# A change to a kernel

A Trainium2 kernel in Tile. Each change is traced through the code before it is run; then its result is given, and at the end why.

## The inputs

From the reference program:

~~~python
D_MODEL = 1024
BATCH = 1
SEQ = 256
DEPTH = 2
CTX_LEN = 256
GRID_W = 64
M_WIDTH = D_MODEL // 2
M_HEAD_DIM = 128
M_HEADS = M_WIDTH // M_HEAD_DIM
N_WIDTH = D_MODEL - M_WIDTH
N_HEAD_DIM = 64
N_HEADS = N_WIDTH // N_HEAD_DIM
MIX_WIDTH = M_WIDTH + N_WIDTH
G_COLS = 4 * M_HEADS
Q_COLS = 2 * M_WIDTH + N_WIDTH
KV_COLS = 2 * M_WIDTH + G_COLS + 2 * N_WIDTH
N_IN = Q_COLS + KV_COLS
CONV_WIDTH = 3
CHUNK = 128
WIN_H = 8
WIN_W = 16
ROPE_AXIS_DIM = M_HEAD_DIM // 2
ROPE_BASE = 10000.0
N_EXPERTS = 16
N_GROUPS = 4
EXPERTS_PER_GROUP = N_EXPERTS // N_GROUPS
TOP_K = 2
MOE_D_FF = 512
NORM_EPS = 1e-6
F_BIAS_LO = 3.0
F_BIAS_HI = 6.0
kernel_name = "hybrid_mlstm_natten_grouped_moe_dit"
_drawn_inputs = setup_inputs
def setup_inputs(seed: int = 0) -> dict:
    key = jax.random.key(seed)
    ks = jax.random.split(key, 24)
    f32 = jnp.float32
    def nrm(k, shape, s):
        return jax.random.normal(k, shape, f32) * s
    gate_base = jnp.concatenate([jnp.zeros((M_HEADS,), f32), jnp.linspace(F_BIAS_LO, F_BIAS_HI, M_HEADS),
                                 jnp.zeros((M_HEADS,), f32), jnp.linspace(F_BIAS_LO, F_BIAS_HI, M_HEADS)])
    return {
        "x": nrm(ks[0], (BATCH, SEQ, D_MODEL), 1.0),
        "c": nrm(ks[1], (BATCH, D_MODEL), 1.0),
        "ctx": nrm(ks[2], (BATCH, CTX_LEN, D_MODEL), 1.0),
        "c_ctx": nrm(ks[3], (D_MODEL,), 1.0),
        "ada_w": nrm(ks[4], (DEPTH, D_MODEL, 6 * D_MODEL), 0.5 * D_MODEL ** -0.5),
        "ada_b": nrm(ks[5], (DEPTH, 6 * D_MODEL), 0.02),
        "norm1_w": 1.0 + nrm(ks[6], (DEPTH, D_MODEL), 0.02),
        "w_in": nrm(ks[7], (DEPTH, D_MODEL, N_IN), D_MODEL ** -0.5),
        "conv_w": nrm(ks[8], (DEPTH, CONV_WIDTH, 2 * M_WIDTH), CONV_WIDTH ** -0.5),
        "conv_b": nrm(ks[9], (DEPTH, 2 * M_WIDTH), 0.02),
        "gate_b": gate_base[None, :] + nrm(ks[10], (DEPTH, G_COLS), 0.1),
        "mnorm_w": 1.0 + nrm(ks[11], (DEPTH, M_WIDTH), 0.02),
        "rpb": nrm(ks[12], (DEPTH, N_HEADS, 2 * WIN_H - 1, 2 * WIN_W - 1), 0.1),
        "w_out": nrm(ks[13], (DEPTH, MIX_WIDTH, D_MODEL), MIX_WIDTH ** -0.5),
        "norm2_w": 1.0 + nrm(ks[14], (DEPTH, D_MODEL), 0.02),
        "router_w": nrm(ks[15], (D_MODEL, N_EXPERTS), D_MODEL ** -0.5),
        "router_b": nrm(ks[16], (N_EXPERTS,), 0.01),
        "exp_w1": nrm(ks[17], (DEPTH, N_EXPERTS, D_MODEL, MOE_D_FF), D_MODEL ** -0.5),
        "exp_w3": nrm(ks[18], (DEPTH, N_EXPERTS, D_MODEL, MOE_D_FF), D_MODEL ** -0.5),
        "exp_w2": nrm(ks[19], (DEPTH, N_EXPERTS, MOE_D_FF, D_MODEL), MOE_D_FF ** -0.5),
        "final_norm_w": 1.0 + nrm(ks[20], (D_MODEL,), 0.02),
    }
def setup_inputs(seed=0):
    import zlib
    import numpy as np
    out = dict(_drawn_inputs(seed))
    spreads = {}
    factors = {'norm1_w': 8.0, 'conv_b': 44.52, 'mnorm_w': 5.593, 'rpb': 8.0, 'final_norm_w': 8.817}
    for name, (base, spread) in spreads.items():
        noise = np.random.default_rng([zlib.crc32(name.encode()), seed]).standard_normal(out[name].shape)
        drawn = base * np.exp(spread * noise) if base else spread * noise
        out[name] = jnp.asarray(drawn.astype(out[name].dtype))
    for name, factor in factors.items():
        out[name] = (out[name] * factor).astype(out[name].dtype)
    return out
~~~

## The kernel

This version passes the check below. Parts that the changes do not touch are left out, as marked.

~~~python
import itertools
from contextlib import ExitStack
import numpy as np
import concourse.bass as bass
import concourse.tile as tile
from concourse import mybir
from concourse.bass import ds
F32 = mybir.dt.float32
F32R = mybir.dt.float32r
BF = mybir.dt.bfloat16
I32 = mybir.dt.int32
AF = mybir.ActivationFunctionType
# ... lines 13 to 16 left out
P = 128
D = 1024
KT = D // P
# ... lines 20 to 24 left out
NE = 16
# ... lines 26 to 29 left out
T2, T4 = 8, 3
# ... lines 31 to 54 left out
def alternate(a, b):
    gens = [a, b]
    while gens:
        g = gens.pop(0)
        if next(g, None):
            gens.append(g)
# ... lines 61 to 64 left out
class Stream:
# ... lines 66 to 68 left out
    def preload(self, n):
        while n and self.units:
            self.raws.append(self.K.load(self.units.pop(0)))
            n -= 1
    def next(self, ahead=None):
        ahead = self.ahead if ahead is None else ahead
        while len(self.parts) < 1 + ahead and (self.raws or self.units):
            if not self.raws:
                self.preload(1)
            self.parts.append(self.K.split(self.raws[0], 2 * self.q))
# ... lines 79 to 82 left out
class Kernel:
# ... lines 84 to 120 left out
        slots = self.work.tile([P, 512], F32, name="slots_f", tag="t2", bufs=T2)[:, :P]
        nc.gpsimd.iota(slots, pattern=[[1, P]], base=0, channel_multiplier=0,
                       allow_small_or_imprecise_dtypes=True)
        self.slots = p.tile([P, P], F32, name="slots")
# ... lines 125 to 142 left out
    def load_x(self, g):
        self.nc.sync.dma_start(self.X[:, g], self.a["x" if g > 1 else "ctx"][g % 2 * P:(g % 2 + 1) * P])
# ... lines 145 to 147 left out
        t = pool.tile([P, 4, 512], F32, name="raw").rearrange("p a b -> p (a b)")
        (queue or self.nc.sync).dma_start(t, src)
        return t.rearrange("p (k n) -> p k n", n=n)
    def split(self, raw, k, n=2):
        pool = self.hilos[self.nhilo % len(self.hilos)]
        self.nhilo += 1
        hi = pool.tile([P, 2, 512], F32R, name="whi")
        lo = pool.tile([P, 2, 512], F32R, name="wlo")
        self.nc.scalar.copy(hi[:, :n], raw[:, k:k + n])
        self.nc.vector.tensor_tensor(lo[:, :n], raw[:, k:k + n], hi[:, :n].bitcast(F32), op=ALU.subtract)
        return hi, lo
    def ps(self, dt=F32):
        return self.psum.tile([P, 512], dt, name="ps")
# ... lines 161 to 165 left out
    def ada_bias(self, l, c, n, step):
# ... lines 167 to 169 left out
        self.nc.sync.dma_start(b[0:2 * n], bass.AP(tensor=src.tensor, offset=src.offset + l * 6 * D + c * 512,
# ... lines 171 to 179 left out
    def ada_norm1(self, l, out, raws):
# ... lines 181 to 187 left out
        A = self.pers.tile([P, KT, 2], F32, name=f"n1A{l}")
        out[l] = (A, S)
        for half in range(2):
# ... lines 191 to 212 left out
    def ada_rows(self, l):
# ... lines 214 to 222 left out
        ps = acc
        nc.tensor.matmul(ps[:32], self.selrow, part, start=True, stop=True)
        nc.scalar.copy(self.mods[:32], ps[:32])
# ... lines 226 to 228 left out
        ps = self.ps()
# ... lines 230 to 232 left out
    def rstd(self, src, n, width, name):
        nc = self.nc
        ss = self.work.tile([P, 16], F32, name="ss" + name)
        junk = self.work.tile([P, 1024], F32, name="junk", tag="t4", bufs=T4)
# ... lines 237 to 242 left out
    def rstd_row(self, g):
        nc = self.nc
        ss = self.work.tile([P, 4], F32, name="n2q", bufs=4)
        junk = self.work.tile([P, 1024], F32, name="junk", tag="t4", bufs=T4)
        for half in range(2):
            s = slice(half * 512, (half + 1) * 512)
            self.squared = nc.scalar.activation(junk[:, s], self.X[:, g, s], AF.Square, accum_out=ss[:, half:half + 1])
        nc.vector.tensor_scalar(ss[:, 2:3], ss[:, 0:1], 1.0 / D, EPS, op0=ALU.mult, op1=ALU.add)
        self.summed = nc.vector.scalar_tensor_tensor(ss[:, 2:3], ss[:, 1:2], 1.0 / D, ss[:, 2:3], op0=ALU.mult,
# ... lines 252 to 254 left out
    def norm1_T(self, r_, use, rows=None):
# ... lines 256 to 258 left out
        for i in range(2):
            r = rows[i] if rows else self.rstd_row(g0 + i)
            xs.append([self.work.tile([P, 512], F32, name="xs", tag="t2", bufs=T2) for _ in range(2)])
            nc.vector.tensor_scalar(xs[i][0], self.X[:, g0 + i, :512], r, None, op0=ALU.mult)
            nc.scalar.mul(xs[i][1], self.X[:, g0 + i, 512:], r)
# ... lines 264 to 271 left out
    def norm1_mod(self, l, k, r_, src):
        nc = self.nc
        A, S = self.ada_out[l]
# ... lines 275 to 319 left out
    def proj_gates(self, l, out):
        nc = self.nc
        v8 = lambda t: t.rearrange("p a b -> p (a b)")[:, :KT * P].rearrange("p (k m) -> p k m", k=KT)
        w = v8(self.raw.tile([P, 4, 512], F32, name="raw"))
        nc.sync.dma_start(w, self.a["w_gates"][l])
        yield True
        hi = v8(self.hilo.tile([P, 2, 512], F32R, name="whi"))
        lo = v8(self.hilo.tile([P, 2, 512], F32R, name="wlo"))
        nc.scalar.copy(hi, w)
        nc.vector.tensor_tensor(lo, w, hi.bitcast(F32), op=ALU.subtract)
        ps = self.ps()
        out.append(ps)
# ... lines 332 to 337 left out
    def conv(self, l, accs, dst, ctx, k_side):
        nc, w = self.nc, self.work
        g0 = 0 if ctx else 1
        Y = []
        for i, ps in enumerate(accs):
# ... lines 343 to 350 left out
            Y.append(y)
        yield True
        for i, y in enumerate(Y):
# ... lines 354 to 369 left out
    def gates(self, l, got):
        nc, w, m = self.nc, self.work, self.mix
        ps = got[0]
        gb = w.tile([64, 2], F32, name="gb")
        nc.gpsimd.dma_start(gb, self.a["gate_cols"][l])
        I = w.tile([P, 512], F32, name="gI", tag="t2", bufs=T2)[:64]
# ... lines 376 to 380 left out
        nc.scalar.copy(I[0:4], ps[0:4])
        nc.scalar.copy(v2(I[32:36]), v(ps[32:36]))
        nc.scalar.copy(Fr[0:4], ps[64:68])
        nc.scalar.copy(v2(Fr[32:36]), v(ps[96:100]))
        R = 36
        I, Fr = I[:R], Fr[:R]
# ... lines 387 to 420 left out
        nc.scalar.copy(WI[:R], wf)
        nc.vector.tensor_tensor(WI[64:64 + R], wf, WI[:R].bitcast(F32), op=ALU.subtract)
        yield True
        at = w.tile([P, 512], F32, name="gat", tag="t2", bufs=T2)[:64]
        nc.gpsimd.memset(at, 0.0)
        nc.scalar.copy(at[0:4], a[0:4])
        nc.scalar.copy(v2(at[32:36]), v(a[32:36]))
# ... lines 428 to 432 left out
        yield "rows"
# ... lines 434 to 451 left out
    def mlstm_head(self, h, lat_only):
# ... lines 453 to 455 left out
        tiles = (2, 3) if lat_only else (0, 1, 2, 3)
# ... lines 457 to 459 left out
        for d in range(2):
# ... lines 461 to 469 left out
            DT.append(dt)
# ... lines 471 to 473 left out
            WT.append(wt)
# ... lines 475 to 479 left out
            WB.append(wb)
# ... lines 481 to 490 left out
        for d in range(2):
            kw = w.tile([P, 4, P], F32, name="kw", tag="t2", bufs=T2)
            nc.vector.tensor_tensor(kw, pk.rearrange("p (g t) -> p g t", g=4), bcast(WT[d], [P, 4, P]), op=ALU.mult)
            KW.append(kw)
# ... lines 495 to 497 left out
        for d in range(2):
# ... lines 499 to 509 left out
            CS.append(C)
# ... lines 511 to 539 left out
    def attention(self, l, tiles, done):
# ... lines 541 to 543 left out
        def scores(g, i):
            lat = g >= 2
            n, s = 512 if lat else 256, slice(g * P, (g + 1) * P)
            if i == 0:
                st[g] = [w.tile([P, 8], F32, name="asum"), None]
            if lat and i % 2 == 0:
                self.B = w.tile([P, 64, 4, 4], F32, name="rpbt", tag="t4", bufs=T4)
# ... lines 551 to 562 left out
            for j in range(2):
                h, S = 2 * i + j, psS[j]
                if lat:
# ... lines 566 to 571 left out
                nc.vector.tensor_reduce(mx, S[:, :n], axis=AX.X, op=ALU.max, negate=True)
                p = w.tile([P, 512], F32, name="pr", tag="t2", bufs=T2)
                nc.scalar.activation(p[:, :n], S[:, :n], AF.Exp, bias=mx, accum_out=st[g][0][:, h:h + 1])
                out.append(p)
            return out
        def turn(g, i, ps):
# ... lines 578 to 580 left out
            for j, p in enumerate(ps):
# ... lines 582 to 585 left out
                (nc.vector.tensor_copy if j and i % 2 else nc.scalar.copy)(t[:, :n], pT[:, :n])
                out.append(t)
# ... lines 588 to 608 left out
        ps, ts = {}, {}
# ... lines 610 to 617 left out
    def transposed(self, src, dst_hi, dst_lo, s, full=None):
        nc = self.nc
        n = src.shape[1] // P
        for kg in range(0, n, 4):
# ... lines 622 to 626 left out
            nc.scalar.copy(dst_hi[:, kg:kg + m, s], p3)
            nc.vector.tensor_tensor(dst_lo[:, kg:kg + m, s], p3, dst_hi[:, kg:kg + m, s].bitcast(F32),
                                    op=ALU.subtract)
    def mixer(self, l):
        nc, tc, a = self.nc, self.tc, self.a
        last = l == DEPTH - 1
        tiles = (2, 3) if last else (0, 1, 2, 3)
        tok = slice(256, 512) if last else slice(0, 512)
        mp = lambda n, side=None: tc.tile_pool(name=f"{n}{l}", bufs=1, side=side, reuse_waits="tile")
        with mp("mixA") as m:
# ... lines 637 to 658 left out
            with mp("mixN") as mn:
# ... lines 660 to 675 left out
                fill = chain(self.proj_T(st, tok, ev_nq), self.proj_T(st, slice(0, 512), ev_nk),
                             self.proj_tok(st, range(4), lambda g, ps: nc.scalar.copy(self.nv[:, g], ps)))
# ... lines 678 to 696 left out
                def mo():
# ... lines 698 to 704 left out
                    mt.extend((m.tile([P, KT, 512], F32R, name="hh"), m.tile([P, KT, 512], F32R, name="hl")))
# ... lines 706 to 708 left out
                def natt_done(g, pO, pR):
                    s = slice(g * P, (g + 1) * P)
                    r = self.work.tile([P, 512], F32, name="nrs", tag="t2", bufs=T2)
                    nc.scalar.copy(r, pR)
# ... lines 713 to 715 left out
                    nc.scalar.copy(mt[0][:, 4:8, s], t3)
# ... lines 717 to 731 left out
    def mixer_front(self, l, got, pg, st, tok):
# ... lines 733 to 745 left out
        def conv(acc, dst, ctx, k_side):
            convs.append(self.conv(l, acc, dst, ctx, k_side))
# ... lines 748 to 750 left out
        v = self.proj_tok(st, range(4), lambda g, ps: nc.scalar.copy(
            self.vt[:, g, :, 0:128], ps.rearrange("p (h e) -> p h e", h=4)))
        if l == 0:
            def xT(k, r_):
                return (self.qT, self.kT)[k // 4][:, k % 4:k % 4 + 2, slice(0, 256) if r_ else slice(256, 512)]
            def keep(r_):
                return lambda k, p3: (nc.scalar.copy if k % 4 else nc.vector.tensor_copy)(xT(k, r_), p3)
# ... lines 758 to 805 left out
        rows = False
        for _ in q:
            rows = rows or next(gates) == "rows"
        for i, _ in enumerate(k):
            if i == 0:
                next(convs[0])
            for _ in range(l + 1):
                rows = rows or next(gates) == "rows"
        while not rows:
            rows = next(gates) == "rows"
# ... lines 816 to 828 left out
    def out_proj(self, l, tiles, mh, ml, pool):
# ... lines 830 to 839 left out
        def add(half, g, acc):
            t = self.work.tile([P, 512], F32, name="ypr", tag="t2", bufs=T2)
            nc.vector.tensor_tensor(t, acc, mb[int(g < 2)], op=ALU.mult)
            x = self.X[:, g, half * 512:(half + 1) * 512]
            nc.vector.tensor_tensor(x, x, t, op=ALU.add)
        def square(half, g):
            junk = self.work.tile([P, 512], F32, name="junk2", tag="t2", bufs=T2)
            nc.scalar.activation(junk, self.X[:, g, half * 512:(half + 1) * 512], AF.Square,
# ... lines 848 to 851 left out
        def mod2(half):
            for r in kinds:
                mb[r] = pool.tile([P, 512], F32, name=f"mb{r}")
                nc.scalar.copy(mb[r], self.mod_bcast(self.mods, 2, half, r))
# ... lines 856 to 902 left out
    def open_right(self, name, l, bufs):
        p = self.tc.tile_pool(name=f"{name}{l}", bufs=bufs, side="right", reuse_waits="tile")
        self.right.append(p)
# ... lines 906 to 909 left out
    def zero_rows(self):
        nc = self.nc
        self.yd = self.dram.tile([2 * T, D], F32, name="yd")
# ... lines 913 to 916 left out
    def norm2_cols(self, l, tiles):
# ... lines 918 to 923 left out
        self.A2 = {r: self.X[:, 0] if l else m.tile([P, D], F32, name=f"A2{r}") for r in kinds}
        self.S2 = {r: self.X[:, 1] if l else m.tile([P, D], F32, name=f"S2{r}") for r in kinds}
        if l:
            self.h2h = m.tile([P, nt, D], F32R, name="h2h")
            self.h2l = m.tile([P, nt, D], F32R, name="h2l")
        else:
            self.hd = self.dram.tile([nt * P, D], F32, name="hd")
# ... lines 931 to 934 left out
        for r in kinds:
            nc.gpsimd.dma_start(self.A2[r], self.row_bcast("norm2_w", l * D, D))
# ... lines 937 to 941 left out
        A = m.tile([P, KT, 2], F32, name="A2c")
        S = m.tile([P, KT, 2], F32, name="S2c")
        for half in range(2):
# ... lines 945 to 964 left out
    def norm2_mods(self, r):
        nc = self.nc
        for half in range(2):
# ... lines 968 to 970 left out
            nc.scalar.copy(self.S2[r][:, s], self.mod_bcast(self.mods, 3, half, r))
    def norm2_turn(self, g, kg):
        nc = self.nc
        pt = self.ps()
        for j in range(4):
            k = kg * 4 + j
            nc.tensor.transpose(pt[:, j * P:(j + 1) * P], self.X[:, g, k * P:(k + 1) * P], self.ident)
        hT = self.work.tile([P, 4, P], F32, name="h2T", tag="t2", bufs=T2)
        self.turned = (nc.scalar.copy if kg else nc.vector.tensor_copy)(hT, pt.rearrange("p (k t) -> p k t", k=4))
        self.h2T[g, kg] = hT
    def norm2_logits(self, l, g, kg):
# ... lines 982 to 992 left out
        nc.vector.tensor_scalar(q[:, 0:1], self.ss2[:, 0, g:g + 1], 1.0 / D, EPS, op0=ALU.mult, op1=ALU.add)
        nc.vector.scalar_tensor_tensor(q[:, 1:2], self.ss2[:, 1, g:g + 1], 1.0 / D, q[:, 0:1], op0=ALU.mult, op1=ALU.add)
# ... lines 995 to 1001 left out
    def norm2_rows(self, l, g):
        nc, w = self.nc, self.work
        r, i = int(g < 2), g - 2 if l else g
        h2 = w.tile([P, D], F32, name="h2", tag="t4", bufs=T4)
        for half in range(2):
            s = slice(half * 512, (half + 1) * 512)
            spare = g == 3 and half == 1 or g == 2 and l == 0
            if spare:
                nc.scalar.mul(h2[:, s], self.X[:, g, s], self.r2[:, g:g + 1])
                nc.gpsimd.tensor_tensor(h2[:, s], h2[:, s], self.A2[r][:, s], op=ALU.mult)
            else:
                nc.vector.scalar_tensor_tensor(h2[:, s], self.X[:, g, s], self.r2[:, g:g + 1], self.A2[r][:, s],
# ... lines 1014 to 1016 left out
        if l:
            nc.scalar.copy(self.h2h[:, i], h2)
# ... lines 1019 to 1036 left out
    def load_rows(self, u):
# ... lines 1038 to 1042 left out
        rows = []
        for i, n in enumerate(("whi", "wlo")):
            t = pool.tile([P, 2, 512], F32, name=n)
            self.nc.sync.dma_start(t.rearrange("p k n -> p (k n)"), u[:, i * 1024:(i + 1) * 1024])
            rows += [t[:, 0], t[:, 1]]
        return rows
    def prefetch(self, n, queue=None):
        while len(self.loaded) < n:
# ... lines 1051 to 1053 left out
            self.loaded.append(self.load_rows(u) if self.whole else self.load(u, queue))
# ... lines 1055 to 1058 left out
    def moe(self, l):
        nc, tc, a = self.nc, self.tc, self.a
        tiles = (2, 3) if l else (0, 1, 2, 3)
        nt = len(tiles)
        with tc.tile_pool(name=f"moe{l}", bufs=1, reuse_waits="tile") as m, \
                tc.tile_pool(name=f"moe2{l}", bufs=2, reuse_waits="tile") as m2, \
# ... lines 1065 to 1081 left out
            self.mb5, self.side = {}, []
            def mod5():
                for r in ((0,) if l else (1, 0)):
                    self.mb5[r] = self.X[:, 0] if l else self.moeA.tile([P, D], F32, name="S20" if r else "S21")
                    for half in range(2):
                        nc.scalar.copy(self.mb5[r][:, half * 512:(half + 1) * 512],
# ... lines 1088 to 1110 left out
    def route_tile(self, l, i):
# ... lines 1112 to 1117 left out
        V.tensor_reduce(mx, lg, axis=AX.X, op=ALU.max, negate=True)
# ... lines 1119 to 1126 left out
        V.tensor_reduce(gs, pr, axis=AX.X, op=ALU.max)
        V.tensor_reduce(gm, gs, axis=AX.X, op=ALU.max)
        V.scalar_tensor_tensor(key[:, 0:4], gs, gm, self.rank16[:, 0:4], op0=ALU.is_equal, op1=ALU.mult)
        V.tensor_reduce(k1, key[:, 0:4], axis=AX.X, op=ALU.max)
# ... lines 1131 to 1133 left out
        for j in range(2):
            c = t("col2", [2])
            V.tensor_reduce(c[:, 0:1], sel, axis=AX.X, op=ALU.max)
            V.scalar_tensor_tensor(key, sel, c[:, 0:1], self.rank16, op0=ALU.is_equal, op1=ALU.mult)
            V.tensor_reduce(c[:, 1:2], key, axis=AX.X, op=ALU.max)
# ... lines 1139 to 1143 left out
        if not l:
            nc.scalar.mul(R["val"][:, i, :, 0], O, self.tokp[:, i:i + 1])
            nc.scalar.copy(R["val"][:, i, 1, 1], O[:, 1])
        G = nc.gpsimd
# ... lines 1148 to 1153 left out
    def route_slots(self, l, i):
# ... lines 1155 to 1158 left out
        else:
            both = self.moeA.tile([P, 2, NE], F32, name="rt_both", bufs=2)
            V.tensor_tensor(both, R["O"][:, i], bcast(self.earlier(i)[:, None, :], [P, 2, NE]), op=ALU.mult)
            V.tensor_reduce(R["slot"][:, i], both, axis=AX.X, op=ALU.add)
# ... lines 1163 to 1199 left out
    def count(self):
# ... lines 1201 to 1206 left out
        V.tensor_reduce(cm, pp, axis=AX.X, op=ALU.max)
# ... lines 1208 to 1216 left out
    def expert_in(self, x, acc):
        nc = self.nc
        acc.extend((self.ps(), self.ps()))
# ... lines 1220 to 1243 left out
    def expert_out(self, aT, py, start, stop):
        nc = self.nc
        ah, al = aT
        w2 = self.take(2)
        for half in range(2):
            for k2 in range(2):
                hi, lo = self.split(w2[half], k2 * 2)
                for kk in range(2):
                    k = k2 * 2 + kk
                    nc.tensor.matmul(py[half], ah[:, k], hi[:, kk], start=start and k == 0, stop=False)
                    nc.tensor.matmul(py[half], al[:, k], hi[:, kk], start=False, stop=False)
                    nc.tensor.matmul(py[half], ah[:, k], lo[:, kk], start=False, stop=stop and k == 3)
                self.aside()
    def aside(self):
        if self.side and next(self.side[0], None) is None:
            self.side.pop(0)
    def pipeline(self, x_of, gate_of, done, per, between=None):
        gens, accs = {}, {}
        def begin(e):
            accs[e] = []
            gens[e] = self.expert_in(x_of(e), accs[e])
            next(gens[e])
        begin(0)
        run(gens[0])
        for e in range(NE):
            if e + 1 < NE:
                begin(e + 1)
            aT = self.expert_act(accs[e], gate_of(e), 1 if e + 1 < NE else 2)
            if between and e + 1 == NE:
                between()
            if e % per == 0:
                py = [self.ps(), self.ps()]
            self.expert_out(aT, py, e % per == 0, e % per == per - 1)
            if e + 1 < NE:
                run(gens[e + 1])
            if e % per == per - 1:
                done(e, py)
    def experts(self, l, nt, R, hd, yd, mod5):
        nc, tc, m, m2 = self.nc, self.tc, self.m, self.m2
        ntok = nt * P
        idx, d = self.dispatch()
        XG = [self.moeA.tile([P, D], F32, name=n) for n in ("A20", "S20", "A21")]
        for x in XG:
            nc.gpsimd.memset(x, 0.0)
        scats = []
        gat = lambda e: self.gather(hd, idx[:, 0, e:e + 1], ntok, XG[e % 3]) if e < NE else None
        gat(0)
        gat(1)
        held = self.routed, self.turned
        self.count()
        with tc.issue_after(self.routed_mm.ins), tc.issue_after(self.routed.ins):
            run(self.fill)
        self.overflow(l, nt, R, hd, yd)
        oht = R["oh"].bitcast(F32)
        Y, kept, lat, halves = {}, [], {}, [slice(0, 512), slice(512, 1024)]
        def x_of(e):
            gat(e + 2)
            x = []
            for half in halves:
                x.append([m2.tile([P, 4, P], F32R, name=n, bufs=3) for n in ("xh", "xl")])
                self.transposed(XG[e % 3][:, half], *x[-1], slice(0, P))
            return x
        def done(e, py):
            if e == NE - 1:
                return combine(py)
            if e == NE - 2:
                return first(py)
            y = self.work.tile([P, D], F32, name="y", tag="t4", bufs=T4)
            for half in range(2):
                nc.scalar.copy(y[:, half * 512:(half + 1) * 512], py[half])
            sc = self.scatter(yd, idx[:, 1, e:e + 1], ntok, y)
            for o in scats:
                self.tc.declare_no_dep(sc.ins, o.ins, reason="other rows")
            scats.append(sc)
            if e == NE - 3:
                self.prefetch(6)
                with tc.issue_after(sc.ins):
                    self.prefetch(8, nc.gpsimd)
                mod5()
                for j in range(2):
                    for i in range(nt):
# ... lines 1325 to 1360 stand in the diff
            self.lat_rows = [self.rstd_row(g) for g in (2, 3)]
            self.lat_done = self.squared, self.summed, self.powed
# ... lines 1363 to 1375 stand in the diff
        nc, tc, m, m2 = self.nc, self.tc, self.m, self.m2
        V, X = nc.vector, self.X
        halves = [slice(0, 512), slice(512, 1024)]
        G, W, A, Y = {}, {}, {}, {}
        slots1 = m.tile([P, 2, B], F32, name="slots1")
        V.tensor_scalar(slots1, self.slots.rearrange("p (b s) -> p b s", b=2), 1.0, None, op0=ALU.add)
        def gather(ps, n, k, oh, b, es):
            i = 0
            for src in (self.h2h, self.h2l):
                for j in range(nt):
                    nc.tensor.matmul(ps[:, n], src[:, j, k * P:(k + 1) * P],
                                     oh[:, j, b, es].rearrange("p e s -> p (e s)"), start=i == 0,
                                     stop=i == 2 * nt - 1, skip_group_check=True)
                    i += 1
        def group(g):
            oh = m2.tile([P, nt, 2, 4, B], F32R, name="goh")
            og = m2.tile([P, nt, 4, B], F32, name="gog")
            for i in range(nt):
                for e in range(4):
                    self.routed = V.tensor_scalar(oh[:, i, :, e], slots1, R["sg"][:, i, 4 * g + e:4 * g + e + 1], None,
                                                  op0=ALU.is_equal)
            yield True
            xT = m2.tile([P, KT, 4, B], F32, name="xT")
            for k in range(0, KT, 2):
                ps = self.ps()
                for kk in range(2):
                    gather(ps, slice(kk * 256, kk * 256 + 256), k + kk, oh, 0, slice(0, 4))
                (nc.scalar.copy if k % 4 else V.tensor_copy)(xT[:, k:k + 2],
                                                             ps.rearrange("p (k e s) -> p k e s", k=2, e=4))
                yield True
            for i in range(nt):
                nc.gpsimd.tensor_tensor(og[:, i], oh[:, i, 1].bitcast(F32),
                                        bcast(R["gate"][:, i, 4 * g:4 * g + 4, None], [P, 4, B]), op=ALU.mult)
            two = lambda i, pr: oh[:, i, 0, 2 * pr:2 * pr + 2].rearrange("p e s -> p (e s)").bitcast(F32)
            ps = self.ps()
            for pr in range(2):
                for i in range(nt):
                    nc.tensor.matmul(ps[:, 4 * pr:4 * pr + 4], two(i, pr), R["gate"][:, i, 4 * g:4 * g + 4],
                                     start=i == 0, stop=i == nt - 1, skip_group_check=True)
            gate = m2.tile([P, 2, 4], F32, name="ggate")
            V.tensor_copy(gate, ps[:, 0:8].rearrange("p (r e) -> p r e", r=2))
            ps = self.ps()
            oht = m2.tile([P, 2, nt, P], F32R, name="goht")
            for pr in range(2):
                for i in range(nt):
                    j = pr * nt + i
                    nc.tensor.transpose(ps[:, j * P:(j + 1) * P], two(i, pr), self.ident)
            nc.scalar.copy(oht, ps.rearrange("p (r i t) -> p r i t", r=2, i=nt))
            G[g] = oh, og, xT, oht, gate
            yield True
        def pair(o, k, x, wa, wb, n):
            for c, wt in ((0, wa), (B, wb)):
                nc.tensor.matmul(o[c:c + B], x, wt, start=k == 0, stop=k == n - 1, tile_position=(0, c),
                                 skip_group_check=True)
        def inner(x, w, ks, ps, odd=0):
            for k in ks:
                pair(ps, k, x(k), w[2 * (k // 4) + 1 - odd][k % 4], w[2 * (k // 4) + odd][k % 4], KT)
        def act(ps, odd=0, gate=None):
            a, b = slice(odd * B, odd * B + B), slice(B - odd * B, 2 * B - odd * B)
            s = self.work.tile([P, 512], F32, name="s1", tag="t2", bufs=T2)
            nc.scalar.activation(s[a], ps[b], AF.Silu)
            if gate is None:
                V.tensor_tensor(s[a], ps[a], s[a], op=ALU.mult)
            else:
                V.scalar_tensor_tensor(s[a], ps[a], gate[a], s[a], op0=ALU.mult, op1=ALU.mult)
            return s[a], self.ident[a, a]
        def turn(s, ident):
            pt = self.ps()
            for j in range(4):
                nc.tensor.transpose(pt[:, j * B:(j + 1) * B], s[:, j * P:(j + 1) * P], ident)
            aT = m2.tile([P, 4, B], F32, name="aT")
            nc.scalar.copy(aT, pt[:, :4 * B].rearrange("p (k s) -> p k s", k=4))
            return aT
        def outer(aT, w):
            py = self.ps()
            for k in range(4):
                pair(py, k, aT[:, k], w[4][k], w[5][k], 4)
            return py
        def rows(y, py):
            for c, s in zip((0, B), halves):
                V.tensor_tensor(y[:, s], py[c:c + B], self.mb5[0][c:c + B, s], op=ALU.mult)
        def extra(e):
# ... lines 1458 to 1463 left out
            nc.scalar.copy(x, ps.rearrange("p (k s) -> p k s", k=KT))
# ... lines 1465 to 1471 left out
            nc.scalar.copy(oht, ps[:B, :nt * P])
            y = self.work.tile([P, D], F32, name="y", tag="t4", bufs=T4)[:B]
            rows(y, outer(aT, W[e]))
            for i in range(nt):
                for h, s in enumerate(halves):
                    nc.tensor.matmul(acc[i][h], oht[:, i * P:(i + 1) * P], y[:, s], start=False, stop=False,
                                     skip_group_check=True)
        def combine(n, last=False):
            oht = G[n // 2][3][:, n % 2]
            for i in range(nt):
                for h, s in enumerate(halves):
                    if last:
                        nc.tensor.matmul(acc[i][h], oht[:, i].bitcast(F32), Y[n][:, s], start=False, stop=True,
                                         skip_group_check=True)
                    else:
                        for part in Y[n]:
                            nc.tensor.matmul(acc[i][h], oht[:, i], part[:, s], start=False, stop=False,
                                             skip_group_check=True)
        def parts(n):
            t = Y[n]
            yh = self.work.tile([P, D], F32R, name="gyh", tag="t4", bufs=T4)
            yl = self.work.tile([P, D], F32R, name="gyl", tag="t4", bufs=T4)
            nc.scalar.copy(yh, t)
            V.tensor_tensor(yl, t, yh.bitcast(F32), op=ALU.subtract)
            Y[n] = yh, yl
        def final(i, x):
            ss = self.work.tile([P, 4], F32, name="n2q", bufs=4)
            o = [self.work.tile([P, 512], F32, name="fin", tag="t2", bufs=T2) for _ in range(2)]
            for h, s in enumerate(halves):
                junk = self.work.tile([P, 512], F32, name="junk2", tag="t2", bufs=T2)
                nc.scalar.activation(junk, x[h], AF.Square, accum_out=ss[:, h:h + 1])
                V.tensor_tensor(o[h], x[h], X[:, 1, s], op=ALU.mult)
            V.tensor_scalar(ss[:, 2:3], ss[:, 0:1], 1.0 / D, EPS, op0=ALU.mult, op1=ALU.add)
            V.scalar_tensor_tensor(ss[:, 2:3], ss[:, 1:2], 1.0 / D, ss[:, 2:3], op0=ALU.mult, op1=ALU.add)
# ... lines 1506 to 1508 left out
            for h, s in enumerate(halves):
# ... lines 1510 to 1515 left out
        acc = [[self.ps() for _ in halves] for _ in range(nt)]
        for i in range(nt):
            for h, s in enumerate(halves):
                nc.tensor.matmul(acc[i][h], self.ident, X[:, 2 + i, s], start=True, stop=False, skip_group_check=True)
# ... lines 1520 to 1523 left out
        nc.gpsimd.dma_start(X[:, 1], self.row_bcast("final_norm_w", 0, D))
# ... lines 1525 to 1527 left out
        for e in range(NE):
# ... lines 1529 to 1535 left out
            if e % 4 == 0 and e + 4 < NE:
                self.side.append(group(e // 4 + 1))
# ... lines 1538 to 1545 left out
            if not odd:
                Y[n] = self.work.tile([P, D], F32, name="yp", tag="t4", bufs=T4)
            py = outer(aT, W.pop(e))
            rows(Y[n][odd * B:odd * B + B], py)
# ... lines 1550 to 1559 left out
        for i in range(nt):
            for h, s in enumerate(halves):
                (V.tensor_copy if h else nc.scalar.copy)(X[:, 2 + i, s], acc[i][h])
        v = nc.values_load(R["cnt"][0:1, 0:1], min_val=0, max_val=nt * P)
        with tc.If(v > P):
            self.overflow_rows(l, nt, R)
            for i in range(nt):
                final(i, [X[:, 2 + i, s] for s in halves])
    def add_mod5(self, y, g, half):
# ... lines 1569 to 1571 left out
        nc.vector.tensor_tensor(t, y, self.mb5[int(g < 2)][:, s], op=ALU.mult)
        nc.vector.tensor_tensor(self.X[:, g, s], self.X[:, g, s], t, op=ALU.add)
    def overflow_expert(self, l, e, src, idx, ntok, gate):
        nc, m, m2, a = self.nc, self.m, self.m2, self.a
        xg = self.work.tile([P, D], F32, name="oxg", tag="t4", bufs=T4)
        nc.gpsimd.memset(xg, 0.0)
        self.gather(src, idx, ntok, xg)
        xT = self.work.tile([P, KT, P], F32, name="oxT", tag="t4", bufs=T4)
# ... lines 1580 to 1587 left out
        for n in range(2):
# ... lines 1589 to 1593 left out
            hps.append(ps)
# ... lines 1595 to 1602 left out
        y = self.work.tile([P, D], F32, name="oy", tag="t4", bufs=T4)
        for half in range(2):
# ... lines 1605 to 1609 left out
            nc.scalar.copy(y[:, half * 512:(half + 1) * 512], ps)
# ... lines 1611 to 1620 left out
                f = m.tile([P, NE, 3], F32, name="of")
# ... lines 1622 to 1632 left out
    def overflow_rows(self, l, nt, R):
        nc, tc, m, m2 = self.nc, self.tc, self.m, self.m2
        V, ntok = nc.vector, nt * P
        hd = self.dram.tile([ntok, D], F32, name="ghd")
        yd = self.dram.tile([2 * ntok, D], F32, name="gyd")
        z = self.work.tile([P, D], F32, name="oz", tag="t4", bufs=T4)
# ... lines 1639 to 1641 left out
        slot = m.tile([P, nt, 2], F32, name="g_slot")
        val = m.tile([P, nt, 2, 3, NE], F32, name="g_val")
        for i in range(nt):
            h2 = self.work.tile([P, D], F32, name="oh2", tag="t4", bufs=T4)
            V.tensor_tensor(h2, self.h2h[:, i].bitcast(F32), self.h2l[:, i].bitcast(F32), op=ALU.add)
            nc.sync.dma_start(hd[i * P:(i + 1) * P], h2)
            for c in range(2):
                O = R["O"][:, i, c]
                V.tensor_tensor(val[:, i, c, 0], O, R["sg"][:, i], op=ALU.mult)
                V.tensor_reduce(slot[:, i, c:c + 1], val[:, i, c, 0], axis=AX.X, op=ALU.add)
# ... lines 1652 to 1686 left out
    def build(self):
        nc, tc, a = self.nc, self.tc, self.a
        with tc.tile_pool(name="pers", bufs=1) as self.pers, \
                tc.tile_pool(name="raw", bufs=RAW) as self.raw, \
                tc.tile_pool(name="hilo", bufs=2) as self.hilo, \
                tc.tile_pool(name="work", bufs=2) as self.work, \
                tc.tile_pool(name="psum", bufs=8, space=PSUM) as self.psum, \
# ... lines 1694 to 1697 left out
            self.X = self.pers.tile([P, 4, D], F32, name="X")
# ... lines 1699 to 1702 left out
            for l in range(DEPTH):
                self.mixer(l)
                self.dump(f"xm{l}", self.X)
                self.moe(l)
                self.dump(f"xo{l}", self.X)
# ... lines 1708 to 1738 left out
def _layout(inputs):
# ... lines 1740 to 1745 left out
    o["ada_w"] = units(g["ada_w"]).transpose(0, 4, 1, 3, 2, 5).reshape(2, 12, 2, P, 2048).copy()
# ... lines 1747 to 1790 left out
~~~

## The check

Each version is built for the chip and then run in the instruction-level simulator with its race detector on. The run must end, and the outputs must be finite and agree with the reference within bounds. A version can fail by a data race, a semaphore race, a deadlock, NaN or inf, wrong values, a read of memory that it has not written, or a refusal by the build. The simulator fills memory that was never written with NaN and refuses most reads of bytes that still belong to an earlier tile. Tile gives a tile its slot at its first write; tiles of one tag take their slots in the order in which the code first writes them, while other ready work may be reordered; a deadlock over slots is found when the kernel is built.

## Change 1, to the kernel above

~~~diff
--- before.py
+++ after.py
@@ -1325,36 +1325,31 @@
                         nc.vector.tensor_scalar(R["oh"][:, i, j], self.slots, float(1 + i * P),
                                                 d[:, 0, NE - 2 + j:NE - 1 + j], op0=ALU.add, op1=ALU.is_equal)
         def first(py):
-            kept.append(modulated(py, XG[(NE + 1) % 3], XG[NE % 3]))
-            for g in (2, 3):
+            kept.extend(modulated(py, XG[(NE + 1 + r) % 3], r) for r in range(2))
+            for g in (2, 3, 0, 1):
                 read(g)
                 for s in halves:
                     y = Y[g][:, 0, s]
                     nc.gpsimd.tensor_tensor(y, y, Y[g][:, 1, s], op=ALU.add)
-                    nc.vector.tensor_tensor(y, y, self.mb5[0][:, s], op=ALU.mult)
+                    nc.vector.tensor_tensor(y, y, self.mb5[int(g < 2)][:, s], op=ALU.mult)
                     nc.vector.tensor_tensor(self.X[:, g, s], self.X[:, g, s], y, op=ALU.add)
-            for g in (0, 1):
-                read(g)
-                for s in halves:
-                    y = Y[g][:, 0, s]
-                    nc.gpsimd.tensor_tensor(y, y, Y[g][:, 1, s], op=ALU.add)
-        def modulated(py, t, y):
+        def modulated(py, t, r):
             for half, s in enumerate(halves):
-                nc.vector.tensor_tensor(t[:, s], py[half], self.mb5[0][:, s], op=ALU.mult)
-                nc.scalar.copy(y[:, s], py[half])
-            return t, y
+                nc.vector.tensor_tensor(t[:, s], py[half], self.mb5[r][:, s], op=ALU.mult)
+            return t
         def rows(ps, j, src, g, s):
             nc.tensor.matmul(ps, oht[:, g, j], src[:, s], start=j == 0, stop=j == 1)
             return ps
         def between():
             for g in (2, 3):
                 for s in halves:
-                    lat[g, s.start] = rows(self.ps(), 0, kept[0][0], g, s)
+                    lat[g, s.start] = rows(self.ps(), 0, kept[0], g, s)
         def read(g):
             Y[g] = self.rawB.tile([P, 4, 512], F32, name="raw").rearrange("p (c h) n -> p c (h n)", c=2)
             self.yread = nc.sync.dma_start(Y[g], yd.rearrange("(c i p) d -> i p c d", c=2, p=P)[g])
         def combine(py):
-            t, y = modulated(py, *(self.work.tile([P, D], F32, name=n, tag="t4", bufs=T4) for n in ("ylat", "y")))
+            new = lambda r: modulated(py, self.work.tile([P, D], F32, name="y", tag="t4", bufs=T4), r)
+            t = new(0)
             for g in (2, 3):
                 for s in halves:
                     nc.vector.tensor_tensor(self.X[:, g, s], self.X[:, g, s], rows(lat[g, s.start], 1, t, g, s), op=ALU.add)
@@ -1363,13 +1358,11 @@
             with ExitStack() as behind:
                 for i in self.lat_done:
                     behind.enter_context(tc.issue_after(i.ins))
+                y = new(1)
                 for g in (0, 1):
                     for s in halves:
-                        z = Y[g][:, 0, s]
-                        ps = rows(rows(self.ps(), 0, kept[0][1], g, s), 1, y, g, s)
-                        nc.vector.tensor_tensor(z, z, ps, op=ALU.add)
-                        nc.gpsimd.tensor_tensor(z, z, self.mb5[1][:, s], op=ALU.mult)
-                        nc.gpsimd.tensor_tensor(self.X[:, g, s], self.X[:, g, s], z, op=ALU.add)
+                        ps = rows(rows(self.ps(), 0, kept[1], g, s), 1, y, g, s)
+                        nc.vector.tensor_tensor(self.X[:, g, s], self.X[:, g, s], ps, op=ALU.add)
         with tc.issue_after(held[0].ins), tc.issue_after(held[1].ins):
             self.pipeline(x_of, lambda e: d[:, 1, e:e + 1], done, 1, between)
     def experts_blocks(self, l, nt, R, mod5):
~~~

### Trace

1. The diff, in order.
 - `first`: `kept` gets two tiles from a generator, `XG[(NE+1+r)%3]` for r = 0, 1, instead of one pair. The loop over `g in (2, 3, 0, 1)` now multiplies by `self.mb5[int(g < 2)]` and adds to `self.X[:, g, s]` for all four tiles.
 - `modulated(py, t, r)`: DVE only, reads two PSUM banks and `mb5[r]`. The ACT copy is gone.
 - `between`: `kept[0]` instead of `kept[0][0]`.
 - `combine`: a lambda `new(r)` makes a `y` tile with tag `t4` per call. `new(0)` comes first and `new(1)` sits inside the `issue_after` block. The matmul result for g = 0, 1 goes straight into X, and the `Y[g]`, `mb5[1]` and gpsimd work there is removed.

2. Indices. `XG` is built from ("A20", "S20", "A21"). With NE = 16, r = 0 gives 17 % 3 = 2 (A21) and r = 1 gives 18 % 3 = 0 (A20). Before, the tiles were 2 and 16 % 3 = 1 (S20). Does XG[0] still hold input needed by an expert? Its users are experts 0, 3, ..., 15, so expert 15 is the last. The gather for 15 is issued in `x_of(13)`, as `gat(e + 2)`. `x_of(15)` is evaluated by `begin(15)` in the trip e = 14, and it transposes XG[0] into `xh`/`xl`. `done(14, py)` comes at the end of that trip, after `run(gens[15])`. So in code order the reads of XG[0] precede the DVE write, and Tile tracks the write-after-read on the tile. `gat(16)` is None, so no later gather lands in XG[0]. XG[2] belongs to expert 14, and its transposes are traced in trip 13. Both tiles are dead when overwritten.

3. Who writes `mb5[1]`, and before which first read? `mod5` runs in `done(13)`. With l = 0 its loop is r = 1 then r = 0, where r = 1 takes name "S20" and r = 0 takes "S21". Both tiles are written over both halves by ACT copies. `first` is in `done(14)`, one trip later, so the read of `mb5[1]` has its writer before it.

4. Does the name "S20" close a cycle? XG[1] and `mb5[1]` share that tag. If the slot is shared, the ACT copy into `mb5[1]` waits for every accessor of XG[1]. After the change those are the memset, the gathers for 1, 4, 7, 10, 13 and the transposes up to `x_of(13)`, which is traced in trip 12. The old accesses in `first` and `combine` (writes of `XG[NE % 3]`, matmul reads of `kept[0][1]`) are gone. That matters, since `first` now needs `mb5[1]`: had its r = 1 product gone into XG[1], that write would need `mb5[1]` and the wait would be circular. With indices 2 and 0 it is not. The wait ends before trip 14, and nothing writes XG[1] afterwards.

5. The generator inside `kept.extend(...)`: `extend` consumes it at once, so `py` and r are bound correctly and both products are traced before the reads. `kept[0]` is the r = 0 tile, `kept[1]` the r = 1 tile. `modulated` is a closure defined before `first` is called.

6. PSUM. `py` of expert 14 has two banks, now read by four DVE ops. In trip 15 `between` takes four `lat` banks and the new `py` takes two. Worst count: 2 (`py` 14) + 2 (accs 15) + 4 (`lat`) = 8 of 8; the new `py` then needs a bank back. `py` 14 frees when DVE finishes with `mb5[0]` and `mb5[1]`, both from work traced in trip 13, and the accs free in `expert_act`. Neither depends on `py` 15. In `combine`: 2 (`py` 15, kept until `new(1)`) + 4 `lat` = 6, leaving two for `rows(self.ps(), ...)`. `lat` banks finish through `t` alone, and the ctx matmuls with j = 1 follow the `y` writes. No circular wait.

7. `t4` has T4 = 3 slots. First writes in code order: `y` from `new(0)`, junk for g = 2, junk for g = 3, `y` from `new(1)`. The last needs one returned. The first `y` is last read by the four `lat` matmuls, which precede the X additions that the squares read; each junk is only written by ACT. So a slot returns without waiting for `new(1)`. Both tiles having the name `y` is harmless, since each call returns its own handle.

8. Does `issue_after` on `self.lat_done` make a loop with `new(1)` inside? Its DVE ops may get edges to `summed` and, depending on the engine of `powed` (line left out), to that one. Those depend on `ss` from the squares, on X of g = 2, 3, on `lat` and on `new(0)`. None reads the second `y` or needs the ctx matmuls. The edges point backwards only.

9. Raw tiles: `read` is called for 2, 3, 0, 1 as before. `Y[0]` and `Y[1]` are now released after `first` instead of in `combine`, so slot pressure falls. `yd` is read after the scatters of experts 0 to 13, also as before; the no-dependency marks are only between scatters, and the change does not touch them.

10. Values for ctx. Old: X += mb5[1] * (Y0 + Y1 + oh14·y14 + oh15·y15). New: X += mb5[1] * (Y0 + Y1) in `first`, then X += oh14·(y14*mb5[1]) + oh15·(y15*mb5[1]). `mb5[1]` is a row broadcast over partitions, so it does not depend on the slot and commutes with the selection matmul. Latent tiles use r = 0 in both places. Slots mixing both kinds are separated by `oht[:, g, j]`, which picks only tokens of tile g. Both products are [128, 512] per half and equal up to fp32 rounding.

11. X for g = 0, 1 is now written twice, in `first` by DVE and in `combine` by DVE. Tile orders the two read-modify-writes, and each uses the same slices. The Trainium skill warns that DVE order alone does not protect a read-after-write, but Tile emits the needed waits.

12. Operands. DVE reads one PSUM input (`py[half]`, or `ps`) and one SBUF input, which the skill's PSUM page allows as at most one tensor input from PSUM. GpSimd touches only `Y[g]` in SBUF. The matmul for ctx keeps start at j = 0 and stop at j = 1 in its own bank, so no `first_mm` clears a neighbour.

13. Weighing: the riskiest new accesses are the write of XG[0] and the early read of `mb5[1]`. The first closes on `x_of(15)` preceding `done(14)`; the second on `mod5()` in `done(13)` together with XG[1] having no user after `x_of(13)`. Slots, banks and the algebra closed as well. The forecast is a pass.

Verdict before the run: it passes the check (chance of passing: 93 in 100).

### Result

The version passed the check. It also gave the right result on a Trainium2 chip.

## Why change 1 passed

A near version deadlocked:

~~~text
DeadlockException: Deadlock detected!
Tile S20_6638 (needed by I-6641, InstTensorCopy from kernel.py::1087) is waiting for a slot of tag 'S20' (without tag= or offset=, a tile's tag is its name) of pool 'moeA0' (bufs=1); all of that tag's slots are held by S20_3540.
Tile whi_6907 (needed by I-6909, InstTensorCopy from kernel.py::156) is waiting for a slot of tag 'whi' (without tag= or offset=, a tile's tag is its name) of pool 'hilo0' (bufs=1); all of that tag's slots are held by whi_6877.
[cut]
~~~

From that version to this one:

~~~diff
--- before.py
+++ after.py
@@ -1326,5 +1326,5 @@
                                                 d[:, 0, NE - 2 + j:NE - 1 + j], op0=ALU.add, op1=ALU.is_equal)
         def first(py):
-            kept.extend(modulated(py, XG[(NE + 1 - r) % 3], r) for r in range(2))
+            kept.extend(modulated(py, XG[(NE + 1 + r) % 3], r) for r in range(2))
             for g in (2, 3, 0, 1):
                 read(g)
~~~

Tile gives a tile its slot at its first write, and the slot is released after the last accessor of the earlier tile. `XG` is built from `("A20", "S20", "A21")`, and `mod5` names `self.mb5[1]` "S20" in the same pool, so `mb5[1]` cannot be written while `XG[1]` has a user left. The message gives `moeA0` and bufs=1.

The new `first` computes each product from `self.mb5[r]` into an `XG` tile. In this version `(NE + 1 + r) % 3` gives 2 and 0: A21 and A20. `XG[1]`'s last use is the transpose of expert 13, traced before `done(13)` calls `mod5()`, so the slot comes free with no help from `mb5[1]`.

The near version's `(NE + 1 - r) % 3` gives 2 and 1. Its r = 1 product writes `XG[1]`, still S20, while reading `mb5[1]`. `XG[1]` could be released only after that write, the write needed `mb5[1]`, and `mb5[1]` needed the slot. The message shows the copy into S20_6638 waiting on S20_3540, likely `XG[1]`; the `whi` wait is likely downstream.

The kernel before the change also wrote `XG[1]` in `first`, but by `nc.scalar.copy(y[:, s], py[half])`. There `mb5[1]` was needed only in `combine`, to scale the sum after it had been taken out of PSUM, and no write or read of `XG[1]` depended on it.

The trace in hindsight. Step 4 decided it, with the indices 17 % 3 = 2 and 18 % 3 = 0 from step 2 and the writer order from step 3. Step 4 left open whether the slot is shared; the near version's message settles that, with tag 'S20', pool 'moeA0' and bufs=1. Step 6 counts banks without the left-out body of `expert_act` and the left-out bank use of `mod_bcast`, and step 8 leaves the engine of `powed` open. The clean build settles both for slot deadlocks, and the right result on the chip supports the algebra of step 10.

To carry over. When a change reuses an old tile as the destination of an operation that reads a newer tile, compare the tags: if both share a one-slot tag, the older tile's last use must not depend on the newer one.
